# A change to a kernel

A Trainium2 kernel in raw Bass. Each change is traced through the code before it is run; then its result is given, and at the end why.

## The inputs

From the reference program:

~~~python
D_MODEL = 1024
BATCH = 1
SEQ = 256
DEPTH = 2
DEC_BATCH = 8
DEC_SEQ = 8
PAST_LEN = 2048
PAGE_SIZE = 128
N_META = 16
MIX_WIDTH = D_MODEL
POOL_WIDTH = MIX_WIDTH // 2
CONV_WIDTH = MIX_WIDTH - POOL_WIDTH
POOL_WINDOWS = (2, 4, 8, 16)
N_POOL_GROUPS = len(POOL_WINDOWS)
POOL_GROUP = POOL_WIDTH // N_POOL_GROUPS
POOL_BUF = max(POOL_WINDOWS) - 1
CONV_KERNEL = 31
CONV_BUF = CONV_KERNEL - 1
IN_COLS = POOL_WIDTH + 2 * CONV_WIDTH
D_FF = ((8 * D_MODEL // 3 + 255) // 256) * 256
N_EXPERTS = 8
TOP_K = 2
EXPERT_FF = 7 * D_MODEL // 2
N_DENSE = (DEPTH + 1) // 2
N_MOE = DEPTH // 2
RMS_EPS = 1e-6
LN_EPS = 1e-5
kernel_name = 'hybrid_pool_conformer_conv_decoder_step'
_drawn_inputs = setup_inputs
def setup_inputs(seed: int = 0) -> dict:
    key = jax.random.key(seed)
    ks = jax.random.split(key, 24)
    f32 = jnp.float32
    def nrm(k, shape, scale):
        return jax.random.normal(k, shape, f32) * scale
    return {
        'x_prompt': nrm(ks[0], (BATCH, SEQ, D_MODEL), 1.0),
        'x_sample': nrm(ks[1], (DEC_BATCH, DEC_SEQ, D_MODEL), 1.0),
        'state_pool': nrm(ks[2], (DEPTH, DEC_BATCH, POOL_BUF, POOL_WIDTH), 1.0),
        'state_conv': nrm(ks[3], (DEPTH, DEC_BATCH, CONV_BUF, CONV_WIDTH), 0.5),
        'meta_tokens': nrm(ks[4], (N_META, D_MODEL), 1.0),
        'norm1_g': 1.0 + nrm(ks[5], (DEPTH, D_MODEL), 0.02),
        'w_in': nrm(ks[6], (DEPTH, D_MODEL, IN_COLS), D_MODEL ** -0.5),
        'pool_w': nrm(ks[7], (DEPTH, N_POOL_GROUPS, POOL_GROUP, POOL_GROUP), POOL_GROUP ** -0.5),
        'pool_scale': 1.0 + nrm(ks[8], (DEPTH, POOL_WIDTH), 0.02),
        'conv_dw_w': nrm(ks[9], (DEPTH, CONV_KERNEL, CONV_WIDTH), CONV_KERNEL ** -0.5),
        'conv_dw_b': nrm(ks[10], (DEPTH, CONV_WIDTH), 0.02),
        'conv_ln_g': 1.0 + nrm(ks[11], (DEPTH, CONV_WIDTH), 0.02),
        'conv_ln_b': nrm(ks[12], (DEPTH, CONV_WIDTH), 0.02),
        'conv_pw_w': nrm(ks[13], (DEPTH, CONV_WIDTH, CONV_WIDTH), CONV_WIDTH ** -0.5),
        'w_out': nrm(ks[14], (DEPTH, MIX_WIDTH, D_MODEL), MIX_WIDTH ** -0.5),
        'norm2_g': 1.0 + nrm(ks[15], (DEPTH, D_MODEL), 0.02),
        'ffn_w_gate': nrm(ks[16], (N_DENSE, D_MODEL, D_FF), D_MODEL ** -0.5),
        'ffn_w_up': nrm(ks[17], (N_DENSE, D_MODEL, D_FF), D_MODEL ** -0.5),
        'ffn_w_down': nrm(ks[18], (N_DENSE, D_FF, D_MODEL), D_FF ** -0.5),
        'router_w': nrm(ks[19], (N_MOE, D_MODEL, N_EXPERTS), D_MODEL ** -0.5),
        'moe_w_gate': nrm(ks[20], (N_MOE, N_EXPERTS, D_MODEL, EXPERT_FF), D_MODEL ** -0.5),
        'moe_w_up': nrm(ks[21], (N_MOE, N_EXPERTS, D_MODEL, EXPERT_FF), D_MODEL ** -0.5),
        'moe_w_down': nrm(ks[22], (N_MOE, N_EXPERTS, EXPERT_FF, D_MODEL), EXPERT_FF ** -0.5),
        'final_norm_g': 1.0 + nrm(ks[23], (D_MODEL,), 0.02),
    }
def setup_inputs(seed=0):
    import zlib
    import numpy as np
    out = dict(_drawn_inputs(seed))
    spreads = {}
    factors = {}
    for name, (base, spread) in spreads.items():
        noise = np.random.default_rng([zlib.crc32(name.encode()), seed]).standard_normal(out[name].shape)
        drawn = base * np.exp(spread * noise) if base else spread * noise
        out[name] = jnp.asarray(drawn.astype(out[name].dtype))
    for name, factor in factors.items():
        out[name] = (out[name] * factor).astype(out[name].dtype)
    return out
~~~

## The kernel

This version passes the check below. Parts that the changes do not touch are left out, as marked.

~~~python
import math
from contextlib import ExitStack
import concourse.bass as bass
from concourse import mybir
F32 = mybir.dt.float32
F32R = mybir.dt.float32r
I32 = mybir.dt.int32
U32 = mybir.dt.uint32
ALU = mybir.AluOpType
ACT = mybir.ActivationFunctionType
AX = mybir.AxisListType
ds = bass.ds
# ... lines 13 to 18 left out
def hybrid_trunk(nc, x_prompt, x_sample, state_pool, state_conv, meta_tokens, norm1_g, w_in, pool_w,
# ... lines 20 to 26 left out
    PW = state_pool.shape[3]
# ... lines 28 to 35 left out
    T = TP + DB * DS
    TT = T // 3
    KC = CW // P
    NG = PW // P
    NFT = FF // P
    WINDOWS = [2 << g for g in range(NG)]
    assert (L, KD, KC, NG, T % 3) == (2, 8, 4, 4, 0) and TT <= P
# ... lines 43 to 46 left out
    WIN_ORDER = [2, 4, 3, 5, 1, 0]
    POOL_ORDER = (2, 3, 0, 1)
    BLK = 32
    NB = P // BLK
    SHIFTS = 2
    NX = TP + NB
    XW = CSEG + 2
    XN = NX + NB * NB * (SHIFTS - 1)
    TAPW = NB * NB * SHIFTS
    ZERO = P - BLK
    O_COLS = NB * TP
    VAR_AT = ((0, 1, 2), (1, 1, 5))
    WARM = (12, 10)
    W_AT, D_AT = (0, 1, 2, 4, 6, 9), (3, 5, 7, 8)
    S_POOL_W, S_PW, S_OUT = 10, 11, 12
    MIX_SLOTS = 16
    DOWN_PARTS = [[6, 6, 5, 5], [6, 6, 5, 5], [8, 8, 6], [8, 8, 6]]
    FFN_BASE = MIX_SLOTS
    N_GU = 2 * (FF // 256)
    DOWN_BASE = FFN_BASE + N_GU
    MIX_BASE = [0, DOWN_BASE + sum(len(x) for x in DOWN_PARTS)]
    MOE_BASE = MIX_BASE[1] + MIX_SLOTS
    NJ = EF // 512
    ES = 6 * NJ
    assert ES % RAW == 0
    CHUNKS = NE + 6
    def gate_slot(j):
        return 0 if j == 0 else 6 * j - 2
    def up_slot(j):
        return gate_slot(j) + 2
    def down_slot(j):
        return 6 * j + 8 if j < NJ - 1 else 6 * j + 4
    def turn_slot(j):
        return gate_slot(1) if j == 0 else down_slot(j - 1)
    HALF_DONE = (5, KD - 1)
    GROUP = {}
    def plan(*names):
        for name in names:
            GROUP[name] = len(GROUP)
    def plan_parts(l, c):
        if len(GROUP) % 2:
            plan(("even", l, c))
        plan(*[("part", l, c, g) for g in range(NB)])
    plan(*[("x", k) for k in range(KD // 2)], ("params",), *[("x", k) for k in range(KD // 2, KD)])
    for l in range(L):
        plan(*[("win", l, 2 * s + i) for s in WIN_ORDER[:2] for i in (0, 1)])
        plan(("past_pool", l), ("past_conv", l, 0), ("past_conv", l, 1))
        plan(*[("win", l, 2 * WIN_ORDER[2] + i) for i in (0, 1)])
        plan(("win", l, 2 * WIN_ORDER[3]))
# ... lines 96 to 105 stand in the diff
            plan(("wout", l, m))
            if l == 1 and m in HALF_DONE:
                plan(*[("htok", t, HALF_DONE.index(m)) for t in range(3)])
        plan(*[("state", l, i) for i in range(5)])
        if l == 0:
            plan(*[("gu", u, i) for u in range(FF // 256) for i in range(4)])
            plan(*[("down", m) for m in range(KD)])
    N_GROUPS = len(GROUP)
    xg = nc.dram_tensor("xg", (CHUNKS * P, D), F32, kind="Internal").ap()
    obuf = nc.dram_tensor("obuf", ((CHUNKS + 1) * P, D), F32, kind="Internal").ap()
    shifted = nc.dram_tensor("shifted", (L * KC, P, XW), F32, kind="Internal").ap()
    last_row = nc.dram_tensor("last_row", (T,), F32, kind="Internal").ap()
    xg_chunks = xg.rearrange("(c p) d -> c p d", p=P)
    obuf_chunks = obuf.rearrange("(c p) d -> c p d", p=P)
    with ExitStack() as ctx:
        def sem(name):
            return ctx.enter_context(nc.semaphore(name))
        def sb(name, shape, dt=F32, at=ctx):
            return at.enter_context(nc.sbuf_tensor(name, shape, dt))
        raw = sb("raw", [P, RAW, SLOT])
        w_hi = sb("w_hi", [P, SPLIT, SLOT], F32R)
        w_lo = sb("w_lo", [P, SPLIT, SLOT], F32R)
        h = sb("h", [P, KD, T])
        ident = sb("ident", [P, P])
        ones = sb("ones", [P, P])
        wide = sb("wide", [P, 2 * P])
        before, iota_slot = wide[:, 0:P], wide[:, P:2 * P]
        spread_blk = wide[:, 0:ZERO + P]
        one_blk = wide[:, ZERO:ZERO + BLK]
        iota_e = sb("iota_e", [P, NE])
        inv_cnt = sb("inv_cnt", [P, 16])
        state_io = sb("state_io", [DB * PB, 5, 512])
        params = sb("params", [P, 64 + L * KC * TAPW])
        rw = sb("rw", [P, KD, NE])
        rwg = sb("rwg", [P, KD, NE])
        nt = sb("nt", [P, 3, 4])
        NG1, NG2, PSC, DWB, LNG, LNB = (0, KD), (16, KD), (32, NG), (40, KC), (48, KC), (56, KC)
        def col(l, which, k):
            c = which[0] + l * which[1] + k
            return params[:, c:c + 1]
        def tap(l, c, j):
            at = 64 + (l * KC + c) * TAPW + j
            return params[:, at:at + 1]
        tap_rows = params[:, 64:].rearrange("p (o j) -> p o j", j=TAPW)
        dense = ExitStack()
        tap_hi = sb("tap_hi", [P, L * KC, TAPW], F32R, dense)
        tap_lo = sb("tap_lo", [P, L * KC, TAPW], F32, dense)
        x_hi = sb("x_hi", [P, KD, T], F32R, dense)
        x_lo = sb("x_lo", [P, KD, T], F32R, dense)
# ... lines 155 to 160 left out
        y_pool = sb("y_pool", [P, NG, T], F32, mixer)
        m_all = sb("m_all", [P, 2, KD, T], F32R, mixer)
        m_hi, m_lo = m_all[:, 0], m_all[:, 1]
        pool_ext = sb("pool_ext", [P, NG, PEXT], F32, mixer)
# ... lines 165 to 170 left out
        turned = m_flat[:, 0:4 * NB * XN].rearrange("p (b h g n) -> p b h g n", b=2, h=2, g=NB)
# ... lines 172 to 180 left out
        block_of = sb("block_of", [P, NB, ZERO + P], F32, first)
# ... lines 182 to 242 left out
        TAP_BLOCKS = ps[:, 7, P:P + NB * L * KC * 2 * NB].rearrange("p (g o n) -> p g o n", g=NB, o=L * KC)
# ... lines 244 to 248 left out
        mm_done, evac = sem("mm_done"), sem("evac")
# ... lines 250 to 256 left out
        pooled, pooled_hi, pooled_lo = sem("pooled"), sem("pooled_hi"), sem("pooled_lo")
# ... lines 258 to 329 left out
        def dense_slots():
            out = []
            for l in range(L):
                mix = {at: blk(w_in[l], 0, KD, 256 * s, 256) for at, s in zip(W_AT, WIN_ORDER)}
                mix.update((at, (("diag", l, c), TAPW, BLK)) for c, at in enumerate(D_AT))
                out += [mix[at] for at in range(S_POOL_W)]
                out.append((pool_w[l].rearrange("g p n -> p g n"), NG, P))
# ... lines 337 to 356 left out
        def pooled_at(g):
            k, hi, lo = (4 + g, x_hi, x_lo) if g in POOL_ORDER[2:] else (g - 2, m_hi, m_lo)
            return hi[:, k, :], lo[:, k, :]
        M_ORDER = (*POOL_ORDER[:2], *range(NG, KD), *POOL_ORDER[2:])
        def tile_raw(l, c):
            return raw_slot(MIX_BASE[l] + D_AT[c])
        def parts_out(l, c):
            return tile_raw(l, c)[:, 0:O_COLS].rearrange("p (g t) -> p g t", g=NB)
        def x_turned(l, c):
            return tile_raw(l, c)[:, 0:NB * XN].rearrange("p (g n) -> p g n", g=NB)
        def parts(n, size=SLOT):
            return raw[:, n % RAW, 0:size], w_hi[:, n % SPLIT, 0:size], w_lo[:, n % SPLIT, 0:size]
        def dense_used():
            out, n_w = [], 0
            for n in range(MOE_BASE):
                b = next(x for x in (MIX_BASE[1], FFN_BASE, 0) if n >= x)
                if b == FFN_BASE and n >= DOWN_BASE:
                    ends = [sum(len(x) for x in DOWN_PARTS[:c + 1]) - 1 for c in range(4)]
                    if n - DOWN_BASE in ends:
                        out.append((mm_done, GROUP[("down", 2 * ends.index(n - DOWN_BASE) + 1)] + 1))
# ... lines 377 to 382 left out
                else:
                    l, i = MIX_BASE.index(b), n - b
                    last = (("win", l, 2 * WIN_ORDER[W_AT.index(i)] + 1) if i in W_AT else
                            ("part", l, D_AT.index(i), NB - 1) if i in D_AT else
                            ("pool", l, POOL_ORDER[-1]) if i == S_POOL_W else
# ... lines 388 to 410 left out
        def split_hi_dense(act, n):
# ... lines 412 to 419 left out
            nc.scalar.activation(hi, r, ACT.Copy).then_inc(hi_done, 1)
# ... lines 421 to 428 left out
        def split_hi_first(act, i):
# ... lines 430 to 433 left out
            nc.scalar.activation(hi, r, ACT.Copy).then_inc(hi_done, 1)
        def split_hi_pass(act, p, i):
# ... lines 436 to 439 left out
            nc.scalar.activation(hi, r, ACT.Copy).then_inc(hi_done, 1)
# ... lines 441 to 446 left out
        def _(sp):
# ... lines 448 to 452 left out
            def turn_tiles(l, half):
# ... lines 454 to 458 left out
                for c in tiles:
# ... lines 460 to 462 left out
                    for i in range(NB):
                        src = shifted[KC * l + c].rearrange("(g c) n -> c g n", g=NB)[:, :, NB * i:NB * i + XN]
                        sp.dma_start(x_turned(l, c)[BLK * i:BLK * (i + 1)], src).then_inc(e_turned[c % 2], 16)
            for n, (src, nk, ncol) in enumerate(SLOTS):
                if is_diag(n):
                    continue
                if n - W_AT[5] in MIX_BASE:
                    for half in (0, 1):
                        turn_tiles(MIX_BASE.index(n - W_AT[5]), half)
                if n >= RAW:
                    reuse(n)
                    if is_diag(n - RAW):
                        _, l, c = SLOTS[n - RAW][0]
                        sp.wait_ge(mm_done, GROUP[("conv", l, c)] + 1)
# ... lines 477 to 535 left out
        def _(pool):
# ... lines 537 to 547 left out
            link(nc.gpsimd.tensor_copy(block_of[:, :, ZERO:ZERO + BLK], ident[:].rearrange("p (g c) -> p g c", g=NB)))
            link(nc.gpsimd.memset(spread_blk, 0.0))
            for i in range(NB):
# ... lines 551 to 568 left out
            def mixer_layer(l):
# ... lines 570 to 585 left out
                for g in POOL_ORDER:
                    pool.wait_ge(evac, GROUP[("win", l, g)] + 1)
# ... lines 588 to 594 left out
                    mean, win = win_sum[:, (g + 1) % 2, :], WINDOWS[g]
                    link(nc.gpsimd.tensor_scalar(mean[:, PB:PEXT], src[:, PB:PEXT], 1.0 / win, 0.0,
                                                 ALU.mult, ALU.add))
                    link(nc.gpsimd.tensor_tensor(mean[:, PB:PB + win - 1], src[:, PB:PB + win - 1],
                                                 inv_cnt[:, 0:win - 1], ALU.mult))
                    link(nc.gpsimd.tensor_tensor(y_pool[:, g, 0:TP], mean[:, PB:PSEG], pool_ext[:, g, PB:PSEG],
                                                 ALU.subtract))
                    link(nc.gpsimd.tensor_tensor(samples(y_pool[:, g, TP:T])[:, :, 0:DS],
                                                 samples(mean[:, PSEG:PEXT])[:, :, PB:PS1],
                                                 samples(pool_ext[:, g, PSEG:PEXT])[:, :, PB:PS1], ALU.subtract))
                    pool.sem_inc(pooled, 1)
                pool.wait_ge(ln_lo, KC * (l + 1))
                for g in range(NG):
# ... lines 608 to 614 left out
                else:
                    pool.wait_ge(mm_done, GROUP[("pool", 1, POOL_ORDER[-1])] + 1)
# ... lines 617 to 619 left out
                if l:
                    pool.wait_ge(mm_done, GROUP[("conv", 1, KC - 1)] + 1)
# ... lines 622 to 708 left out
        def split_hi_gu(act, i, s):
# ... lines 710 to 712 left out
            nc.scalar.activation(hi, r, ACT.Copy).then_inc(hi_done, 1)
# ... lines 714 to 718 left out
        def _(act):
            split_to, split_at = splitter(act, split_hi_dense)
# ... lines 721 to 723 left out
                act.dma_start(par_rows[at:at + L * n, :], w.rearrange("l (k p) -> (l k) p", p=P)
                              ).then_inc(par_landed, 16)
            act.dma_start(dw_rows[:], conv_dw_w.rearrange("l t c -> t l c")).then_inc(taps_landed, 16)
            def x_hi_parts(i, l, which, ks=range(KD)):
                for k in ks:
                    if k == 0:
                        act.wait_ge(evac, max(h_group(i, 0), GROUP[("params",)] + 1))
                    act.wait_ge(evac, h_group(i, k))
                    nc.scalar.activation(x_hi[:, k, :], h[:, k, :], ACT.Copy, scale=col(l, which, k)
                                         ).then_inc(x_hi_done, 1)
            def mixer_layer(l):
                b = MIX_BASE[l]
                if l == 0:
                    split_to(b + W_AT[1])
                    for t, dump in enumerate((y, z, scratch)):
                        flat = dump[0:TT].rearrange("p k t -> p (k t)")[:, 0:D]
                        nc.scalar.activation(flat, x_tok[:, t, :], ACT.Square, accum_out=nt[0:TT, t, 3:4]
                                             ).then_inc(x_sq_done, 1)
                    act.dma_start(rw[:], router_w[0].rearrange("(k p) e -> p k e", p=P)).then_inc(rw_landed, 16)
                split_to(b + W_AT[2])
                split_to(b + W_AT[3])
                def past_rows():
                    act.wait_ge(evac, GROUP[("past_pool", l)])
                    act.wait_ge(mm_done, GROUP[("past_pool", l)] + 1)
                    nc.scalar.activation(
                        pool_ext[:, :, PSEG:PEXT].rearrange("p g (b t) -> p g b t", b=DB)[:, :, :, 0:PB],
                        ps[:, GROUP[("past_pool", l)] % MM_BANKS, 0:NG * DB * PB].rearrange(
                            "p (g b t) -> p g b t", g=NG, b=DB), ACT.Copy).then_inc(evac, 1)
                    for i in (0, 1):
                        act.wait_ge(mm_done, GROUP[("past_conv", l, i)] + 1)
                        nc.scalar.activation(
                            conv_ext[:, 2 * i:2 * i + 2, CSEG:CEXT].rearrange("p g (b t) -> p g b t", b=DB)[:, :, :, 0:CB],
                            ps[:, GROUP[("past_conv", l, i)] % MM_BANKS, 0:2 * DB * CB].rearrange(
                                "p (g b t) -> p g b t", g=2, b=DB), ACT.Copy).then_inc(evac, 1)
                def conv_with_bias(c):
                    act.wait_ge(evac, GROUP[("conv", l, c)])
                    act.wait_ge(mm_done, GROUP[("conv", l, c)] + 1)
                    nc.scalar.activation(y[:, c, 0:TP], ps[:, GROUP[("conv", l, c)] % MM_BANKS, 0:TP], ACT.Identity,
                                         bias=col(l, DWB, c)).then_inc(y_prompt_ready, 1)
                    act.wait_ge(y_prompt_ready, KC * l + c + 1)
                    act.sem_inc(evac, 1)
                def gated(half):
                    for i in (0, 1):
                        c = 2 * half + i
                        act.wait_ge(z_scaled, KC * l + c + 1)
                        nc.scalar.activation(z[:, 2 + i, :], z[:, 2 + i, :], ACT.Tanh, scale=0.5
                                             ).then_inc(tanh_done, 1)
                def turned_high(c):
                    act.wait_ge(e_turned[c % 2], 16 * NB * (2 * l + c // 2 + 1))
# ... lines 773 to 783 stand in the diff
                            rows = slice(BLK * q, BLK * (q + 1))
                            nc.scalar.activation(parts_out(l, c)[rows, g:g + 2, :],
                                                 ps[rows, at % MM_BANKS:at % MM_BANKS + 2, q:q + TP], ACT.Copy
                                                 ).then_inc(part_out, 1)
                        act.wait_ge(part_out, 2 * NB * (KC * l + c) + NB * (g // 2 + 1))
                        act.wait_ge(evac, at)
                        act.sem_inc(evac, 2)
                past_rows()
                gated(0)
                if l == 0:
                    act.wait_ge(taps_spread, 1)
                    nc.scalar.activation(tap_hi[:].rearrange("p o (g n) -> p g o n", g=NB), TAP_BLOCKS, ACT.Copy
# ... lines 796 to 822 stand in the diff
                split_to(b + S_PW)
                for c in range(KC):
                    act.wait_ge(ln_centred, KC * l + c + 1)
                    nc.scalar.activation(z[:, c, :], y[:, c, :], ACT.Square).then_inc(ln_sq, 1)
                for c in range(KC):
                    act.wait_ge(ln_scaled, KC * l + c + 1)
                    step[0] += 1
                    nc.scalar.activation(z[:, c, :], y[:, c, :], ACT.Silu, scale=col(l, LNG, c), bias=col(l, LNB, c)
                                         ).then_inc(act_step, 1)
                    act.wait_ge(act_step, step[0])
                    if c == 0:
                        act.wait_ge(mm_done, GROUP[("win", l, 2 * WIN_ORDER[-1] + 1)] + 1)
                    nc.scalar.activation(x_hi[:, c, :], z[:, c, :], ACT.Copy).then_inc(ln_act, 1)
                for g in POOL_ORDER[:2]:
                    m_high(("pool", l, g), g, col(l, PSC, g))
                split_to(b + S_OUT)
                pooled_high(POOL_ORDER[2])
                for m in range(KC):
                    if m == KC - 1:
                        pooled_high(POOL_ORDER[3])
                    m_high(("pw", l, m), NG + m, 1.0)
                for g in POOL_ORDER[2:]:
                    m_high(("pool", l, g), g, col(l, PSC, g))
                for s in range(4):
                    split_to(b + S_OUT + 2 + s)
                    if l == 0:
                        x_hi_parts(1, 0, NG2, (2 * s, 2 * s + 1))
                    elif s >= 2:
                        split_hi_first(act, s - 2)
            half = SLOT // 2
            act.wait_ge(half_landed, 16)
            nc.scalar.activation(w_hi[:, 0, 0:half], raw[:, 0, 0:half], ACT.Copy).then_inc(half_hi_done, 1)
            for k in range(KD // 2, KD):
                act.wait_ge(evac, GROUP[("x", k)])
                act.wait_ge(mm_done, GROUP[("x", k)] + 1)
                nc.scalar.activation(h[:, k, :], ps[:, GROUP[("x", k)] % MM_BANKS, 0:T], ACT.Copy).then_inc(evac, 1)
            x_hi_parts(0, 0, NG1, range(KD // 2))
            act.wait_ge(landed[0], 16)
            nc.scalar.activation(w_hi[:, 0, half:SLOT], raw[:, 0, half:SLOT], ACT.Copy).then_inc(hi_done, 1)
            split_at[0] = 1
            x_hi_parts(0, 0, NG1, range(KD // 2, KD))
            mixer_layer(0)
            def gate_up(i, uu, split):
                u = i * 3 + uu
                split(2 * uu + 2)
                for x in (0, 1):
                    act.wait_ge(gate_scaled, u * 2 + (x + 1))
                    nc.scalar.activation(gs[:, x, :], gs[:, x, :], ACT.Silu).then_inc(silu_done, 1)
                split(2 * uu + 3)
                for x in (0, 1):
                    act.wait_ge(f_ready, u * 2 + (x + 1))
                    nc.scalar.activation(f_hi[:, ds(u * 2 + x, 1), :], us[:, x:x + 1, :], ACT.Copy
# ... lines 875 to 879 left out
            for uu in range(FU - 3 * LOOPS):
                gate_up(LOOPS, uu, lambda s: split_to(FFN_BASE + 6 * LOOPS + s))
            n = DOWN_BASE
            for c, ks in enumerate(DOWN_PARTS):
                for _ in ks:
                    split_to(n + 2)
# ... lines 886 to 895 left out
            for t in range(3):
                act.wait_ge(mm_done, GROUP[("htok", t, 1)] + 1)
                nc.scalar.activation(yt[:, t, 512:1024], ps[0:TT, GROUP[("htok", t, 1)] % MM_BANKS, :], ACT.Copy
                                     ).then_inc(evac, 1)
            token_squares(lambda t, i: og[:, 0, t, 0:512], [(t, 1) for t in range(3)], lambda t, i: act.wait_ge(evac, GROUP[("htok", t, 1)] + 1), hn_sq)
            for i, (_, rows) in enumerate(state_dsts(1)):
                name = ("state", 1, i)
                act.wait_ge(mm_done, GROUP[name] + 1)
                nc.scalar.activation(state_io[0:rows, i, :], ps[0:rows, GROUP[name] % MM_BANKS, :], ACT.Copy
                                     ).then_inc(evac, 1)
            def scaled_row(t):
                act.wait_ge(hn_done, 3 + t + 1)
                nc.scalar.activation(hs[:, t, :], hn[:, t, :], ACT.Copy, scale=nt[0:TT, t, 1:2]).then_inc(hn_scaled, 1)
            def gathered_hi(p, halves=(0, 1)):
                for i in halves:
                    act.wait_ge(gather_done, p * 2 + (i + 1))
                    nc.scalar.activation(xg_hi[:, 4 * i:4 * i + 4, :], (X0, X1)[i].rearrange("p (k s) -> p k s", k=4),
                                         ACT.Copy).then_inc(xg_hi_done, 1)
            def out_copy(p):
                act.wait_ge(d_done, p + 1)
                act.wait_ge(o_stored, p * 16 + 16)
                for i in (0, 1):
                    nc.scalar.activation(o[:, 512 * i:512 * (i + 1)], D_[:, i, :], ACT.Copy).then_inc(o_done, 1)
            def expert_pass(p):
                def after(i):
                    for j in range(NJ):
# ... lines 922 to 927 left out
                        if i == turn_slot(j):
                            act.wait_ge(t_done, c + 2)
                            nc.scalar.activation(ft_hi[:, j % 2], T_.rearrange("p (k s) -> p k s", k=4), ACT.Copy
# ... lines 931 to 967 left out
            for i in (0, 1):
                if i:
                    act.wait_ge(d_done, n_pass + 1)
                nc.scalar.activation(o_hi[:, 512 * i:512 * (i + 1)], D_[:, i, :], ACT.Copy).then_inc(o_hi_done, 1)
# ... lines 972 to 975 left out
        def _(dve):
            split_to, split_at = splitter(dve, split_lo_dense)
# ... lines 978 to 1041 left out
            def mixer_layer(l):
                b = MIX_BASE[l]
                def conv_samples(c, halves=(0, 1)):
                    taps = tap_rows[:, l * KC + c, 0:TAPS].unsqueeze(1).unsqueeze(1).broadcast_to([P, HB, DS, TAPS])
                    prod_s = scratch[:].rearrange("p k t -> p (k t)")[:, T:T + HB * DS * TAPS].rearrange(
                        "p (b t j) -> p b t j", b=HB, t=DS)
                    for i in halves:
                        past = samples(conv_ext[:, c, CSEG:CEXT])[:, HB * i:HB * (i + 1), :]
                        windows = bass.AP(past.tensor, past.offset, [*past.ap[0:2], [1, DS], [1, TAPS]])
                        link(nc.vector.tensor_tensor(prod_s, windows, taps, ALU.mult))
                        out = y[:, c, TP + HB * DS * i:TP + HB * DS * (i + 1)]
                        link(nc.vector.tensor_reduce(out.rearrange("p (b t) -> p b t", b=HB), prod_s, AX.X, ALU.add))
                    if halves[-1]:
                        link(nc.vector.tensor_scalar(y[:, c, TP:T], y[:, c, TP:T], col(l, DWB, c), None, ALU.add))
                        dve.sem_inc(y_ready, 1)
                split_to(b + 1)
# ... lines 1058 to 1063 left out
                split_to(b + W_AT[2])
# ... lines 1065 to 1069 left out
                def value(half):
                    for i in (0, 1):
                        g = ("win", l, 2 * WIN_ORDER[2 * half] + i)
# ... lines 1073 to 1075 left out
                def gate(half, outs=(0, 1)):
                    for i in outs:
                        g = ("win", l, 2 * WIN_ORDER[2 * half + 1] + i)
# ... lines 1079 to 1088 left out
                        nc.vector.scalar_tensor_tensor(samples(conv_ext[:, c, CSEG:CEXT])[:, :, CB:CS1],
                                                       samples(z[:, 2 + i, TP:T]), 1.0, samples(z[:, i, TP:T]),
                                                       ALU.add, ALU.mult).then_inc(v_done, 1)
                    dve.wait_ge(v_done, 8 * l + 4 * (half + 1))
                def tap_blocks(c):
                    if l == 0 and c == 0:
                        dve.wait_ge(tap_lo_done, 1)
                        dve.wait_ge(consts, 2)
                    n = b + D_AT[c]
                    _, hi, lo = parts(n, slot_size(n))
                    wait_used_dense(dve, n - SPLIT)
                    for out, taps in ((hi, tap_hi[:, KC * l + c, :].bitcast(F32)), (lo, tap_lo[:, KC * l + c, :])):
                        nc.vector.tensor_tensor(out.rearrange("p (k n) -> p k n", k=TAPW),
                                                one_blk.unsqueeze(1).broadcast_to([P, TAPW, BLK]),
                                                taps.unsqueeze(2).broadcast_to([P, TAPW, BLK]), ALU.mult
                                                ).then_inc(blocks_done, 1)
                def turned_low(c):
                    dve.wait_ge(e_hi_done, KC * l + c + 1)
                    nc.vector.tensor_tensor(turned[:, c % 2, 1], x_turned(l, c), turned[:, c % 2, 0].bitcast(F32),
                                            ALU.subtract).then_inc(e_lo_done, 1)
                def pool_in(s, i):
                    g = 2 * WIN_ORDER[s] + i
                    made(("win", l, g))
                    link(nc.vector.tensor_tensor(pool_ext[:, g, PB:PSEG], bank(("win", l, g))[:, 0:TP],
                                                 rstd[:, 0:TP], ALU.mult))
                    nc.vector.tensor_tensor(samples(pool_ext[:, g, PSEG:PEXT])[:, :, PB:PS1],
                                            samples(bank(("win", l, g))[:, TP:T]), samples(rstd[:, TP:T]),
                                            ALU.mult).then_inc(evac, 1)
                value(0)
                gate(0)
                dve.wait_ge(ext_zero, l + 1)
                dve.wait_ge(evac, GROUP[("past_conv", l, 1)] + 1)
                gated(0)
                if l == 0:
                    dve.wait_ge(tap_hi_done, 1)
                    nc.vector.tensor_tensor(tap_lo[:].rearrange("p o (g n) -> p g o n", g=NB), TAP_BLOCKS,
                                            tap_hi[:].bitcast(F32).rearrange("p o (g n) -> p g o n", g=NB), ALU.subtract
                                            ).then_inc(tap_lo_done, 1)
                split_to(b + W_AT[3])
                tap_blocks(0)
                value(1)
                turned_low(0)
                tap_blocks(1)
                turned_low(1)
                gate(1, (0,))
                conv_samples(0)
                dve.wait_ge(evac, GROUP[("part", l, 0, NB - 1)] + 1)
                gate(1, (1,))
                gated(1)
# ... lines 1138 to 1154 stand in the diff
                    nc.vector.tensor_tensor(lo, y_pool[:, g, :], hi.bitcast(F32), ALU.subtract).then_inc(pooled_lo, 1)
                def m_low(name, k, scale=None):
                    dve.wait_ge(m_hi_done, KD * l + M_ORDER.index(k) + 1)
                    src, hi = bank(name)[:, 0:T], m_hi[:, k, :].bitcast(F32)
                    ins = (nc.vector.tensor_tensor(m_lo[:, k, :], src, hi, ALU.subtract) if scale is None else
                           nc.vector.scalar_tensor_tensor(m_lo[:, k, :], src, scale, hi, ALU.mult, ALU.subtract))
                    ins.then_inc(evac, 1)
                n = b + W_AT[5]
                r, hi, lo = parts(n)
                half = SLOT // 2
                def low_half(i, ready):
                    cols = slice(half * i, half * (i + 1))
                    nc.vector.tensor_tensor(lo[:, cols], r[:, cols], hi[:, cols].bitcast(F32), ALU.subtract).then_inc(ready, 1)
                split_to(n - 1)
                dve.wait_ge(hi_done, n + 1)
                low_half(0, pool_half_lo)
                low_half(1, lo_done)
                dve.wait_ge(sums_done, SUMS[("mean", l)] + 1)
                for c in range(KC):
                    nc.vector.scalar_tensor_tensor(y[:, c, :], SUM_BANK, -1.0 / CW, y[:, c, :], ALU.mult, ALU.add
                                                   ).then_inc(ln_centred, 1)
                split_at[0] = n + 1
                dve.wait_ge(ln_centred, KC * (l + 1))
                dve.sem_inc(sums_read, 1)
                split_to(b + S_PW)
                for g in POOL_ORDER[:2]:
                    pooled_low(g)
                rstd_by_token(("var", l), CW, 1e-5)
                dve.wait_ge(evac, GROUP[("conv", l, KC - 1)] + 1)
                pool_in(5, 0)
                dve.wait_ge(sums_done, SUMS[("spread var", l)] + 1)
                for c in range(KC):
                    nc.vector.tensor_tensor(y[:, c, :], y[:, c, :], SUM_BANK, ALU.mult).then_inc(ln_scaled, 1)
                pool_in(5, 1)
                for c in range(KC):
                    dve.wait_ge(ln_act, KC * l + c + 1)
                    nc.vector.tensor_tensor(x_lo[:, c, :], z[:, c, :], x_hi[:, c, :].bitcast(F32), ALU.subtract
                                            ).then_inc(ln_lo, 1)
                dve.sem_inc(sums_read, 1)
                for g in POOL_ORDER[:2]:
                    m_low(("pool", l, g), g, col(l, PSC, g))
                split_to(b + S_OUT)
                pooled_low(POOL_ORDER[2])
                for m in range(KC):
                    if m == KC - 1:
                        pooled_low(POOL_ORDER[3])
                    m_low(("pw", l, m), NG + m)
                for g in POOL_ORDER[2:]:
                    m_low(("pool", l, g), g, col(l, PSC, g))
                split_to(b + S_OUT + 1)
                for s in range(4):
# ... lines 1206 to 1219 left out
                    if s < 3:
                        split_to(b + S_OUT + 2 + s)
# ... lines 1222 to 1232 left out
                split_to(b + S_OUT + 5)
# ... lines 1234 to 1260 left out
            for uu in range(FU - 3 * LOOPS):
                gate_up(LOOPS, uu, lambda s: split_to(FFN_BASE + 6 * LOOPS + s))
            n = DOWN_BASE
            for c, ks in enumerate(DOWN_PARTS):
                for part in range(len(ks)):
                    split_to(n + 2)
# ... lines 1267 to 1471 left out
        def _(pe):
# ... lines 1473 to 1539 left out
            def turn_states(l):
# ... lines 1541 to 1546 left out
                for i, (_, rows) in enumerate(state_dsts(l)):
                    out = group(("state", l, i))
                    for g in range(NG):
                        ins = nc.tensor.transpose(out[0:rows, P * g:P * (g + 1)], srcs[i](g), ident[:])
                    ins.then_inc(mm_done, 1)
            def mixer_layer(l):
                b = MIX_BASE[l]
                def w_in_slot(s, halves=(0, 1), between=None):
                    n = b + W_AT[s]
                    split_ready(n)
                    for i in halves:
                        ready = (lambda k: pe.wait_ge(x_lo_done, KD * 2 * l + k + 1)) if s == 0 and i == 0 else None
                        project(("win", l, 2 * WIN_ORDER[s] + i), n, i, 256, ready, between)
                if l == 0:
                    outs = [group(("win", 0, 2 * WIN_ORDER[0] + i)) for i in (0, 1)]
# ... lines 1562 to 1581 left out
                else:
                    w_in_slot(0)
                    token_sums(("norm", 2 * l), sqs, sq_ready, 2 * l)
                w_in_slot(1)
# ... lines 1586 to 1591 left out
                for g in range(NG):
                    ins = nc.tensor.transpose(out[:, n_rows * g:n_rows * (g + 1)], state_io[:, 0, P * g:P * (g + 1)],
                                              ident[0:n_rows, 0:n_rows])
                ins.then_inc(mm_done, 1)
                for i in (0, 1):
                    out = group(("past_conv", l, i))
                    for c in (0, 1):
                        for hb in (0, 1):
                            at = n_rows * (2 * c + hb)
                            ins = nc.tensor.transpose(out[:, at:at + n_rows],
                                                      state_io[:, 1 + hb, P * (2 * i + c):P * (2 * i + c + 1)],
                                                      ident[0:n_rows, 0:n_rows])
                    ins.then_inc(mm_done, 1)
                if l == 0:
                    pe.wait_ge(consts, 2)
                    for g in range(NB):
                        for i in range(NB):
                            taps = tap_rows.rearrange("p o (m j) -> p o m j", m=SHIFTS)[:, :, :, NB * i:NB * (i + 1)]
                            ins = nc.tensor.matmul(TAP_BLOCKS[:, g].rearrange("p o (m q) -> p o m q", m=SHIFTS),
                                                   block_of[:, g, ZERO - BLK * i:ZERO + P - BLK * i], taps,
                                                   start=i == 0, stop=i == NB - 1)
                    ins.then_inc(taps_spread, 1)
                w_in_slot(2)
                def mean_of(c):
                    pe.wait_ge(y_ready, KC * l + c + 1)
                    pe.wait_ge(y_prompt_ready, KC * l + c + 1)
                    return nc.tensor.matmul(SUM_BANK, ones[:], y[:, c, :], start=(c == 0), stop=(c == KC - 1))
                def conv_parts(c):
                    hi, lo = dense_slot(b + D_AT[c], P)
                    pe.wait_ge(blocks_done, 2 * (KC * l + c + 1))
                    pe.wait_ge(e_lo_done, KC * l + c + 1)
                    for g in range(NB):
                        out = group(("part", l, c, g))
                        for m in range(SHIFTS):
                            at = NB * NB * m
                            ins = mm3(out[:, 0:NX], hi[:, SHIFTS * g + m, :], lo[:, SHIFTS * g + m, :],
                                      turned[:, c % 2, 0, g, at:at + NX], turned[:, c % 2, 1, g, at:at + NX],
                                      m == 0, m == SHIFTS - 1)
                        ins.then_inc(mm_done, 2 if g == 0 and ("even", l, c) in GROUP else 1)
                def conv_fold(c):
                    out = group(("conv", l, c))
                    pe.wait_ge(evac, GROUP[("part", l, c, NB - 1)] + 1)
                    for g in range(NB):
                        ins = nc.tensor.matmul(out[:, 0:TP], spread_blk[:, ZERO - BLK * g:ZERO + P - BLK * g],
                                               parts_out(l, c)[:, g, :], start=g == 0, stop=g == NB - 1)
                    ins.then_inc(mm_done, 1)
                w_in_slot(3, (0,))
                conv_parts(0)
                w_in_slot(3, (1,))
# ... lines 1641 to 1650 stand in the diff
                    out = group(("pool", l, g))
                    hi, lo = dense_slot(b + S_POOL_W, P)
                    pe.wait_ge(pooled_lo, NG * l + POOL_ORDER.index(g) + 1)
                    x = pooled_at(g)
                    mm3(out[:, 0:T], hi[:, g, :], lo[:, g, :], x[0], x[1], True, True).then_inc(mm_done, 1)
                pe.wait_ge(sums_read, SUMS[("mean", l)])
                for c in range(KC):
                    ins = mean_of(c)
                ins.then_inc(sums_done, 1)
                def square_sums():
                    pe.wait_ge(sums_read, SUMS[("var", l)])
                    for c in range(KC):
                        pe.wait_ge(ln_sq, KC * l + c + 1)
                        for t in range(3):
                            ins = nc.tensor.matmul(TOKEN_SUMS[:, t:t + 1], z[:, c, TT * t:TT * (t + 1)], ones[:, 0:1],
                                                   start=(c == 0 and t == 0), stop=(c == KC - 1 and t == 2))
                    ins.then_inc(sums_done, 1)
                n = b + W_AT[5]
                outs = [group(("win", l, 2 * WIN_ORDER[5] + i)) for i in (0, 1)]
                hi, lo = dense_slot(n, 256)
                for q in (0, 1):
                    if q:
                        split_ready(n)
                    else:
                        pe.wait_ge(pool_half_lo, l + 1)
                    for i in (0, 1):
                        cols = slice(P * i, P * (i + 1))
                        for k in range(q * KD // 2, (q + 1) * KD // 2):
                            if (q, i, k) == VAR_AT[0]:
                                square_sums()
                            if (q, i, k) == VAR_AT[1]:
                                spread(("spread var", l), 2 * l + 2)
                            ins = mm3(outs[i][:, 0:T], hi[:, k, cols], lo[:, k, cols], x_hi[:, k, :], x_lo[:, k, :],
                                      k == 0, k == KD - 1)
                        if q:
                            ins.then_inc(mm_done, 1)
                split_ready(b + S_POOL_W)
                for g in POOL_ORDER[:2]:
                    pool_map(g)
                split_ready(b + S_PW)
                for m in range(KC):
                    ready = (lambda k: pe.wait_ge(ln_lo, KC * l + k + 1)) if m == 0 else None
                    project(("pw", l, m), b + S_PW, m, CW, ready)
                for g in POOL_ORDER[2:]:
                    pool_map(g)
                def logits(k):
                    pe.wait_ge(evac, GROUP[("wout", 1, k)] + 1)
                    if k == 0:
                        pe.wait_ge(rwg_done, KD)
# ... lines 1700 to 1704 left out
                for s in range(4):
                    split_ready(b + S_OUT + s)
                    hi, lo = dense_slot(b + S_OUT + s, 256)
                    for i in (0, 1):
                        out = group(("wout", l, 2 * s + i))
                        for k in M_ORDER:
                            if s == 0 and i == 0:
                                pe.wait_ge(evac, GROUP[("pool", l, k) if k < NG else ("pw", l, k - NG)] + 1)
# ... lines 1713 to 1723 left out
                    if l == 1 and m in HALF_DONE:
                        i = HALF_DONE.index(m)
# ... lines 1726 to 1896 left out
~~~

## The check

Each version is built for the chip and then run in the instruction-level simulator with its race detector on. The run must end, and the outputs must be finite and agree with the reference within bounds. A version can fail by a data race, a semaphore race, a deadlock, NaN or inf, wrong values, a read of memory that it has not written, or a refusal by the build. The simulator fills memory that was never written with NaN and refuses most reads of bytes that still belong to an earlier tile.

## Change 1, to the kernel above

~~~diff
--- before.py
+++ after.py
@@ -96,10 +96,10 @@
         plan_parts(l, 0)
         plan(("win", l, 2 * WIN_ORDER[3] + 1))
         plan_parts(l, 1)
-        plan(("conv", l, 0), ("win", l, 2 * WIN_ORDER[4]))
+        plan(("conv", l, 0), *[("win", l, 2 * WIN_ORDER[4] + i) for i in (0, 1)], ("conv", l, 1))
         plan_parts(l, 2)
         plan_parts(l, 3)
-        plan(("conv", l, 1), ("win", l, 2 * WIN_ORDER[4] + 1), ("conv", l, 2), ("conv", l, 3))
+        plan(("conv", l, 2), ("conv", l, 3))
         plan(*[("win", l, g) for g in POOL_ORDER[2:]], *[("pool", l, g) for g in POOL_ORDER[:2]])
         plan(*[("pw", l, m) for m in range(KC)], *[("pool", l, g) for g in POOL_ORDER[2:]])
         for m in range(KD):
@@ -773,11 +773,15 @@
                     if c > 1:
                         act.wait_ge(mm_done, GROUP[("part", l, c - 2, NB - 1)] + 1)
                     nc.scalar.activation(turned[:, c % 2, 0], x_turned(l, c), ACT.Copy).then_inc(e_hi_done, 1)
-                def part_rows(c):
-                    if ("even", l, c) in GROUP:
+                def pooled_high(g):
+                    q = POOL_ORDER.index(g)
+                    act.wait_ge(pooled, NG * l + q + 1)
+                    nc.scalar.activation(pooled_at(g)[0], y_pool[:, g, :], ACT.Copy).then_inc(pooled_hi, 1)
+                def part_rows(c, pairs=(0, 2)):
+                    if pairs[0] == 0 and ("even", l, c) in GROUP:
                         act.wait_ge(evac, GROUP[("even", l, c)])
                         act.sem_inc(evac, 1)
-                    for g in range(0, NB, 2):
+                    for g in pairs:
                         at = GROUP[("part", l, c, g)]
                         act.wait_ge(mm_done, at + 2)
                         for q in range(NB):
@@ -796,27 +800,24 @@
                                          ).then_inc(tap_hi_done, 1)
                 turned_high(0)
                 turned_high(1)
-                part_rows(0)
+                part_rows(0, (0,))
                 split_to(b + W_AT[4])
+                part_rows(0, (2,))
                 gated(1)
                 part_rows(1)
                 conv_with_bias(0)
                 turned_high(2)
                 turned_high(3)
+                conv_with_bias(1)
+                pooled_high(POOL_ORDER[0])
                 part_rows(2)
                 part_rows(3)
-                conv_with_bias(1)
-                def pooled_high(g):
-                    q = POOL_ORDER.index(g)
-                    act.wait_ge(pooled, NG * l + q + 1)
-                    nc.scalar.activation(pooled_at(g)[0], y_pool[:, g, :], ACT.Copy).then_inc(pooled_hi, 1)
+                conv_with_bias(2)
                 def m_high(name, k, scale):
                     act.wait_ge(mm_done, GROUP[name] + 1)
                     nc.scalar.activation(m_hi[:, k, :], ps[:, GROUP[name] % MM_BANKS, 0:T], ACT.Copy, scale=scale
                                          ).then_inc(m_hi_done, 1)
-                pooled_high(POOL_ORDER[0])
                 split_to(b + W_AT[5])
-                conv_with_bias(2)
                 conv_with_bias(3)
                 split_to(b + S_POOL_W)
                 pooled_high(POOL_ORDER[1])
@@ -1138,17 +1139,16 @@
                 split_to(b + W_AT[4])
                 tap_blocks(2)
                 tap_blocks(3)
-                turned_low(2)
-                turned_low(3)
-                conv_samples(1, (0,))
                 dve.wait_ge(evac, GROUP[("conv", l, 0)] + 1)
                 pool_in(4, 0)
                 split_to(b + D_AT[3])
+                conv_samples(1, (0,))
+                turned_low(2)
+                turned_low(3)
+                pool_in(4, 1)
                 conv_samples(1, (1,))
                 conv_samples(2)
                 conv_samples(3)
-                dve.wait_ge(evac, GROUP[("conv", l, 1)] + 1)
-                pool_in(4, 1)
                 def pooled_low(g):
                     hi, lo = pooled_at(g)
                     dve.wait_ge(pooled_hi, NG * l + POOL_ORDER.index(g) + 1)
@@ -1641,10 +1641,10 @@
                 conv_parts(1)
                 conv_fold(0)
                 w_in_slot(4, (0,))
+                w_in_slot(4, (1,))
+                conv_fold(1)
                 conv_parts(2)
                 conv_parts(3)
-                conv_fold(1)
-                w_in_slot(4, (1,))
                 conv_fold(2)
                 conv_fold(3)
                 def pool_map(g):
~~~

### Trace

1. Diff in order.
 - Plan: `("win", l, 2 * WIN_ORDER[4] + 1)` and `("conv", l, 1)` move ahead of the parts of c = 2 and 3. Group numbers, PSUM banks, `mm_done` and `evac` thresholds change.
 - ACT helpers: `pooled_high` is defined earlier, and `part_rows` gains `pairs`.
 - ACT body: part 0 is copied in two pieces around `split_to(b + W_AT[4])`. `conv_with_bias(1)` and `pooled_high(POOL_ORDER[0])` move before `part_rows(2)`, and `conv_with_bias(2)` moves before `split_to(b + W_AT[5])`. These touch `y`, `m_hi`, `pooled_hi` and `evac`.
 - DVE: `turned_low(2)` and `turned_low(3)` move after `pool_in(4, 0)` and `split_to(b + D_AT[3])`. `pool_in(4, 1)` moves up, and the wait on `("conv", l, 1)` goes.
 - PE: `w_in_slot(4, (1,))` and `conv_fold(1)` move before `conv_parts(2)`.

2. Group numbers, layer 0. x and params take 0..8, win 9..12, past 13..15, win 16, 17 and 18. Length 19 is odd, so "even" is 19 and part 0 is 20..23. Win is 24, "even" 25, part 1 26..29, conv 0 is 30, win g=2 is 31, win g=3 is 32, conv 1 is 33. Length 34 is even, so part 2 is 34..37 and part 3 is 38..41, then conv 2 is 42 and conv 3 is 43. The total is as before. In layer 1, with FF = 2816, the start is 119: part 0 is 130..133, part 1 136..139, conv 0 140, win 141 and 142, conv 1 143, parts 144..151, conv 152 and 153. Pairs start on even numbers in both layers. PE issues its groups in exactly this order.

3. Is `evac` still raised in group order? `conv_with_bias(0)` takes it from 30 to 31. DVE waits for `GROUP[("conv", l, 0)] + 1` = 31, and `pool_in(4, 0)` makes it 32. `pool_in(4, 1)` makes it 33 from the same strict FIFO queue. `conv_with_bias(1)` waits for 33 and gives 34. `part_rows(2)` waits for 34 and then 36, `part_rows(3)` ends at 42, and conv 2 and 3 give 43 and 44. `pool_in(5, 0)` waits for 44. The dropped wait on conv 1 belonged to the old order, in which win g=3 followed conv 1. The chain holds.

4. Does the split of `part_rows(0)` disturb its counts? With `pairs=(0,)` the "even" branch moves `evac` 19 to 20, four copies bring `part_out` to 4, and `evac` becomes 22. With `pairs=(2,)` the branch is skipped, `part_out` must reach 8, and `evac` becomes 24. The threshold `2 * NB * 0 + NB * (g // 2 + 1)` gives 4 and 8. Default `(0, 2)` equals the old range. DVE's wait for 24 before `gate(1, (1,))` comes after both pieces. ACT's split of slot 6 between them needs an older slot freed by PE; its exact waits are left out, but the PE work up to group 24 needs nothing from the second piece unless `MM_BANKS` were very small.

5. Is there a cycle through the new waits? ACT runs `turned_high(2)` and `turned_high(3)`, then waits for `evac` 33. DVE reaches `pool_in(4, 1)` after `turned_low(3)`, which needs only `e_hi_done` 4, already issued by ACT. PE makes win 31, win 32 and conv 1 before `conv_parts(2)`, which wants `e_lo_done` 3. No printed line closes a cycle. The one place left open is `split_to(b + D_AT[3])`, now in front of `turned_low(2)`. If its treatment of diag slots waited for `hi_done` 9, ACT would give that only after `part_rows(3)`, which needs `turned_low`. The body of `split_lo_dense` is left out, so this stays undecided.

6. Where does the early `pooled_high(POOL_ORDER[0])` write? `POOL_ORDER[0]` is 2, so `pooled_at(2)` takes `k, hi, lo = g - 2, m_hi, m_lo`: the output is `m_hi[:, 0, :]`. `m_hi` is `m_all[:, 0]`. T = 272 + 64 = 336, so the write covers elements 0..335 of each partition of `m_all`.

7. What else lives there? `turned = m_flat[:, 0:4 * NB * XN]`. NX = 272 + 4 = 276, XN = 276 + 16 = 292, and 4 * 4 * 292 = 4672 elements. `m_all` holds 2 * 8 * 336 = 5376 per partition. The definition of `m_flat` is left out; its name and this size fit a flat view of `m_all`, and `m_hi` alone, 2688, would be too small. In `turned`, b = 0, h = 0, g = 0 is elements 0..291, and g = 1 starts at 292. So the write replaces all of `turned[:, 0, 0, 0]` and 44 columns of g = 1.

8. Who still needs those elements? For c = 2, c % 2 = 0. `turned_high(2)` writes `turned[:, 0, 0]`, `turned_low(2)` reads it on DVE, and `conv_parts(2)` reads `turned[:, c % 2, 0, g, at:at + NX]` on PE. The DVE read is safe: `conv_with_bias(1)` waited for `evac` 33, which `pool_in(4, 1)` gives, after `turned_low(2)` in DVE's FIFO. The PE read remains.

9. Does anything order ACT's write behind PE's read? Before the write ACT has waited for `mm_done` 34 (conv 1), `evac` 33, and `pooled` 1. `conv_fold(1)` precedes `conv_parts(2)` on PE, so `mm_done` 34 says nothing of groups 34..37. `pooled` 1 comes from Pool after `evac` 32, which also predates the parts. The first ACT wait for a c = 2 part is `act.wait_ge(mm_done, at + 2)` in `part_rows(2)`, which now comes after the write. In the old order both `part_rows(2)` and `part_rows(3)` stood in front, and their waits for all part matmuls protected the buffer.

10. Does PE in turn wait for the write? `conv_parts(2)` waits for `blocks_done` and `e_lo_done`, neither of which the pooled copy raises; `pooled_hi` leads to `pooled_low`, long after. The bank-reuse waits concern older groups. So the two are unordered both ways: ACT writes about when PE streams c = 2's inputs. If the write lands first, the channel block g = 0 is convolved with pooled values, giving wrong output as well. Layer 1 repeats the pattern.

11. Remaining places. `pooled_low(2)` writes `m_lo[:, 0, :]`, elements 2688..3023, inside b = 1 of `turned`; it waits for `pooled_hi` and still follows DVE's wait for `ln_centred`'s inputs, which need conv 3, so it is safe. `pooled_high(POOL_ORDER[1])` writes `m_hi[:, 1, :]` after `conv_with_bias(3)`, behind all parts. `conv_with_bias(2)` before slot 9's split needs only `evac` 42 and `conv_fold(2)`, both available. `conv_samples(1)` in its two halves uses a `scratch` region with `link`, and `y_ready` is raised only by the second half.

12. Weighing: the counters close by the printed lines. The pooled copy into `m_hi[:, 0, :]` overlaps the live `turned` buffer of c = 2 with no ordering, on every schedule, and the race detector should report it. Two rivals rank lower: a hang through the unseen diag split, and wrong values from the same overlap. The forecast is a data race between ACT's write and PE's reads in `conv_parts(2)`.

Verdict before the run: it fails with a data race (chance of passing: 7 in 100).

### Result

The version failed with a data race.

~~~text
RaceCondition: Single-core race (core 0)
WRITE(m_all) without proper synchronization with prior op READ(m_all) which is PE instruction #383, but this WRITE is only synchronized with PE instructions through #380.
Prior Instruction I-5194 :  PE Matmult out=[dt.float32@ps_set+2048:[[4096, 128], [1, 276]]] in=[dt.float32r@m_all_set:[[5376, 128], [1, 276]], dt.float32r@w_lo_set+2048:[[6144, 128], [1, 128]]] start_tensor_calc=False stop_tensor_calc=False tile_size=(128, 128) tile_position=(0, 0) 
Current Instruction I-1566 : ACT Activation wait:S[pooled]>=1 out=[dt.float32r@m_all_set:[[5376, 128], [1, 336]]] in=[dt.float32@y_pool_set+672:[[1344, 128], [1, 336]], 0, 1, 0] func=ActivationFunctionType.Copy  update:S[pooled_hi]++1
~~~

## Trying a fix

Steps 6 to 9 already found this fault. The message's WRITE covers 336 columns of m_all from its start, with wait pooled>=1: pooled_high(POOL_ORDER[0]). Its READ, PE #383, streams 276 of those columns for c = 2, while the WRITE is synchronized only through PE #380.

~~~diff
--- before.py
+++ after.py
@@ -810,6 +810,6 @@
                 turned_high(3)
                 conv_with_bias(1)
+                part_rows(2)
                 pooled_high(POOL_ORDER[0])
-                part_rows(2)
                 part_rows(3)
                 conv_with_bias(2)
~~~

part_rows(2) ends with mm_done waits that cover all four groups of c = 2, so the pooled write then follows every PE read of that buffer. The c = 3 inputs start at element 2336, beyond column 335, so part_rows(3) may stay behind. The wait on pooled needs only earlier work, which closes no printed cycle. A later fault in layer 1 or in left-out split code could still have been hidden; that risk looks small. Chance of passing: 88 in 100.

The patched version passed the check.

The run confirms the order: the pooled copy now follows the `mm_done` waits in `part_rows(2)`, and the moved line cures the fault. The patched version was not run on a chip. It gives up only the copy's place ahead of `part_rows(2)`; the copy still precedes `part_rows(3)`. The forecast's element 2336 rests on `m_flat`, and its remark on `pooled` rests partly on Pool lines, which are left out. The write overlaps only channel blocks g = 0 and g = 1 of c = 2, so by the printed lines the first `mm_done` wait of `part_rows(2)`, set before the copy, would cover those reads too; that form was not run.

## Why change 1 failed

The deciding rule comes from the message and from the Trainium skill's page "Trainium Architecture — The Big Picture": engines run independently and order only through semaphores. A wait for an earlier PE group, here `conv_fold(1)`, says nothing of the matmuls that PE issues after it.

In the starting kernel `part_rows(2)` and `part_rows(3)` stood before the copy, and their `act.wait_ge(mm_done, at + 2)` covered every part matmul.

A chip could let ACT overwrite the convolution input before PE reads it; how often is not run.

The trace in hindsight. The forecast was right, by the true cause. Step 9 decided it, with steps 6 to 8 for the overlap. Step 7 inferred `m_flat` as a view of `m_all`; the message bears out that `turned` lies there. Step 5 left `split_to(b + D_AT[3])` before `turned_low(2)` open, because the splitter's body is left out; the patched version keeps that order and passes, so no hang lies there in the simulator. Step 4's remark on `MM_BANKS` also rested on a left-out value, and the patched version keeps the split of `part_rows(0)`. That PE might read pooled values, as step 10 says, is not run.

To carry over. When a copy is moved ahead of other waits on its own engine, find every view of the destination tensor and check that a wait before the new position covers the last read, by another engine, of the bytes that the copy overwrites, not merely an earlier group of that engine.
